# A change to a kernel

A Trainium2 kernel in raw Bass. Each change is traced through the code before it is run; then its result is given, and at the end why.

## The inputs

From the reference program:

~~~python
D_MODEL = 1024
BATCH = 1
SEQ = 256
DEPTH = 2
CTX_LEN = 256
GRID_W = 64
RET_HEADS = 4
RET_DK = 128
RET_DV = 128
RET_W = RET_HEADS * RET_DV
RET_CHUNK = 128
NA_HEADS = 8
NA_DH = 64
NA_W = NA_HEADS * NA_DH
NA_WIN_ROWS = 8
NA_WIN_COLS = 16
NA_ROW_BLOCK = 8
GQA_HEADS = 8
GQA_KV_HEADS = 2
GQA_DH = 64
GQA_W = GQA_HEADS * GQA_DH
GQA_KV_W = GQA_KV_HEADS * GQA_DH
Q_BLOCK = 128
ROPE_THETA = 10000.0
EPS = 1e-6
N_BRANCH = 3
IN_SPLITS = (RET_W, RET_W, RET_W, RET_W, NA_W, NA_W, NA_W, NA_W, GQA_W, GQA_KV_W, GQA_KV_W, GQA_W, N_BRANCH * D_MODEL)
IN_COLS = 4 * RET_W + 4 * NA_W + 2 * GQA_W + 2 * GQA_KV_W + N_BRANCH * D_MODEL
N_MIXERS = 2
N_A = (DEPTH + 1) // 2
N_B = DEPTH // 2
D_FF = 2816
LRU_WIDTH = D_MODEL
LRU_HEADS = 16
LRU_HEAD_DIM = LRU_WIDTH // LRU_HEADS
LRU_C = 8.0
CONV_WIDTH = 4
SG_WIDTH = D_MODEL
SG_HEADS = 8
SG_HEAD_DIM = SG_WIDTH // SG_HEADS
CHUNK = 128
NORM_EPS = 1e-6
_drawn_inputs = setup_inputs
def setup_inputs(seed=0):
    out = dict(first_inputs(seed))
    for name, value in second_inputs(seed + 1).items():
        if name != "x":
            out[name + "_2"] = value
    return out
def setup_inputs(seed=0):
    import zlib
    import numpy as np
    out = dict(_drawn_inputs(seed))
    spreads = {}
    factors = {'norm_w': 2.894,
     'ret_gn_w': 5.487,
     'na_rpb': 8.0,
     'q_norm_w': 8.0,
     'k_norm_w': 8.0,
     'rec_gate_a_b_2': 60.81,
     'rec_gate_x_b_2': 32.919,
     'sg_v_norm_2': 3.601}
    for name, (base, spread) in spreads.items():
        noise = np.random.default_rng([zlib.crc32(name.encode()), seed]).standard_normal(out[name].shape)
        drawn = base * np.exp(spread * noise) if base else spread * noise
        out[name] = jnp.asarray(drawn.astype(out[name].dtype))
    for name, factor in factors.items():
        out[name] = (out[name] * factor).astype(out[name].dtype)
    return out
~~~

## The kernel

This version passes the check below. Parts that the changes do not touch are left out, as marked.

~~~python
from contextlib import ExitStack
import numpy as np
import concourse.bass as bass
from concourse import mybir
F32 = mybir.dt.float32
F32R = mybir.dt.float32r
ALU = mybir.AluOpType
ACT = mybir.ActivationFunctionType
AX_X = mybir.AxisListType.X
P = 128
D = 1024
KC = D // P
SEQ = 256
BOTH = 2 * SEQ
DEPTH = 2
GRID_W = 64
# ... lines 17 to 35 left out
    for layer in range(DEPTH):
# ... lines 37 to 63 left out
    for layer in range(DEPTH):
# ... lines 65 to 76 left out
TILES = tile_order()
NT = len(TILES)
SPLIT_TILES = [t for t, tile in enumerate(TILES) if tile[0] != "ada"]
SPLIT_NO = {t: n for n, t in enumerate(SPLIT_TILES)}
NS = len(SPLIT_TILES)
def column_tile(w, cols):
    return w[:, cols].reshape(KC, P, P).transpose(1, 0, 2).reshape(P, D)
# ... lines 84 to 91 stand in the diff
    for t, (kind, layer, *which) in enumerate(TILES):
        n = which[0]
        cols = slice(P * n, P * n + P)
        if kind == "ada":
            out[t] = a["ada_w"][layer][P * which[1]:P * which[1] + P, D * n:D * n + D]
        elif kind in ("gq", "gg"):
            out[t] = column_tile(a["w_in"][layer], IN_AT[kind] + GQA_COLS[n])
        elif kind in IN_AT:
            out[t] = column_tile(a["w_in"][layer], slice(IN_AT[kind] + P * n, IN_AT[kind] + P * n + P))
# ... lines 101 to 104 left out
        elif kind == "w_out":
            out[t] = column_tile(a[kind][layer], cols)
        elif kind in ("ffn_g", "ffn_u"):
            i = which[1] * P + (D_FF if kind == "ffn_u" else 0)
            out[t] = column_tile(a[f"ffn{n + 1}_w_in_2"][layer], slice(i, i + P))
        elif kind == "ffn_o":
            out[t] = a[f"ffn{n + 1}_w_out_2"][layer][P * which[1]:P * which[1] + P]
        elif kind == "rec_y":
            out[t] = column_tile(a["rec_w_in_2"][0], cols)
        elif kind == "rec_r":
            out[t] = column_tile(a["rec_w_in_2"][0], slice(D + P * n, D + P * n + P))
        elif kind == "rec_o":
            out[t] = column_tile(a["rec_w_out_2"][0], cols)
        elif kind == "sg_u":
            out[t] = column_tile(a["sg_w_in_2"][0], cols)
# ... lines 120 to 134 left out
def lay_out_params(a):
    rows = {
        "c": by_partition(a["c"]), "c_ctx": by_partition(a["c_ctx"]), "ada_b": by_partition(a["ada_b"]),
        "norm_w": by_partition(a["norm_w"]), "ret_gn_w": by_partition(a["ret_gn_w"]),
        "q_norm_w": np.tile(a["q_norm_w"], (1, 2)).T, "k_norm_w": np.tile(a["k_norm_w"], (1, 2)).T,
# ... lines 140 to 148 left out
    return np.ascontiguousarray(np.concatenate([rows[n] for n, _ in PARAMS], axis=1))
# ... lines 150 to 154 left out
def shape_tables():
# ... lines 156 to 164 left out
    rows = {
# ... lines 166 to 171 left out
    return np.concatenate([rows[n].astype(np.float32) for n, _ in CONSTS], axis=1)
# ... lines 173 to 178 left out
class Step:
    def __init__(self, kind, n, rows=None, m_spread=None, spread=None, chunks=None, first=None, last=None,
# ... lines 181 to 185 left out
                 t_use=None, t_uses=None, tile=None, turn=None, u=None, up=None, what=None):
        self.kind, self.n = kind, n
        self.rows, self.m_spread, self.spread = rows, m_spread, spread
        self.chunks, self.first, self.last, self.units, self.how = chunks, first, last, units, how
        self.add_n, self.at, self.b, self.base = add_n, at, b, base
        self.before, self.bias, self.blocks, self.bn_at = before, bias, blocks, bn_at
# ... lines 192 to 195 left out
        self.key_at, self.keys, self.layer, self.live = key_at, keys, layer, live
        self.m, self.m_n, self.mixer, self.norm = m, m_n, mixer, norm
        self.o_use, self.outs, self.part, self.s_use = o_use, outs, part, s_use
        self.slot, self.src, self.t = slot, src, t
        self.t_use, self.t_uses, self.tile, self.turn = t_use, t_uses, tile, turn
        self.u, self.up, self.what = u, up, what
class Schedule:
# ... lines 203 to 210 left out
        self.background = []
# ... lines 212 to 219 left out
    def use(self, bank):
        n = self.uses.get(bank, 0)
        self.uses[bank] = n + 1
        return n
    def add(self, kind, **fields):
        step = Step(kind=kind, n=self.count(kind), **fields)
        self.steps.append(step)
        return step
# ... lines 228 to 264 left out
    def product(self, what, src, n, blocks=KC, parts=(3, 3, 2), **fields):
# ... lines 266 to 287 left out
def schedule_layer(s, layer, h_norm):
# ... lines 289 to 295 left out
        return s.product(what, n=n, **src())
    def key(name, g):
        g.k_job = s_add_evac(proj(name, BOTH), "key", g)
    def value(name, g):
        job = proj(name, BOTH)
        g.v_evac = s.add_after_split("value_rows", job=job, g=g)
        def turn():
            g.v_turn = s.add("value_turn", evac=g.v_evac, g=g, m=s.use("M"))
# ... lines 304 to 318 left out
    def softmax_units(g):
# ... lines 320 to 333 left out
        def turn(u):
            u.t_use = s.use("T")
            s.use("T")
            s.add("turn_probs", u=u)
        def both(u, after):
            def run():
# ... lines 340 to 343 left out
        def ends(u, after):
            def run():
# ... lines 346 to 349 left out
        after = dict(zip(units, units[1:] + [None]))
# ... lines 351 to 364 left out
    def retention_units(g):
        def decay():
            g.decay = s.add("decay", g=g)
        def slot(j):
            def run():
# ... lines 370 to 379 left out
        g.bias = s.add("bias", g=g)
# ... lines 381 to 385 left out
        s.background = softmax_units(g)
# ... lines 387 to 404 left out
        s.background = retention_units(g)
# ... lines 406 to 428 left out
    def norm_job(name, g, what, n):
        job = proj(name, n)
        evac = s.add_after_split("head_evacuate", job=job, what=what, g=g, cols=n)
        def norm():
            st = s.add("head_norm", job=job, what=what, g=g, cols=n, m=s.use("M"), evac=evac,
                       rows=s.count("rows"))
# ... lines 435 to 457 left out
        s.background = [rest, rest, rest] * (c == 0) + softmax_units(g)
# ... lines 459 to 464 left out
    norm = new_norm(s, live if layer == 0 else SEQ)
# ... lines 466 to 468 left out
        square(s, norm, dc, 1, up, after_split=True)
# ... lines 470 to 473 left out
        norm.cols = BOTH
    return norm
def ada_tile(s, section, k):
# ... lines 477 to 480 left out
    s.add("ada_tile", tile=s.tile, u=s.section, k=k)
    s.tile += 1
    if k == KC - 1:
# ... lines 484 to 486 left out
        def turn():
            done.m = s.use("M")
            s.add("ada_turn", u=done)
# ... lines 490 to 496 left out
def norm_mean(s, norm):
    norm.m, norm.rows = s.use("M"), s.count("rows")
    s.add("norm_mean", norm=norm)
def norm_spread(s, norm):
    norm.m_spread = s.use("M")
    s.add("norm_spread", norm=norm)
def square(s, norm, k, chunks, up, after_split=False):
    add = s.add_after_split if after_split else s.add
# ... lines 505 to 507 left out
    st = add("square", norm=norm, k=k, blocks=chunks, up=up, first=i == 0, last=last, slot=i % 2,
             before=norm.units[i - 2] if i >= 3 and norm.add_n != "pe" else None, outs=None,
             add_n=s.count("sq_add") if summed else None)
# ... lines 511 to 513 left out
def follow(s, norm, q, ups, after_split=False):
# ... lines 515 to 519 left out
        norm.gate = (norm.gate or []) + [(2 * q, ups[2 * q + 1])]
        return
    square(s, norm, 2 * q, 2, ups[2 * q + 1], after_split)
def late_squares(s, norm):
    for k, up in norm.gate or []:
        square(s, norm, k, 2, up)
def normed(s, norm, k):
    split = norm.how == "ada"
    st = s.add("normed", norm=norm, k=k, f=s.count("f") if norm.how == "out" else None,
               h=s.count("h") if split else None)
    if split:
        st.how = "act" if norm.layer or k % 2 == 0 else "dve"
        st.at = s.count("shift_" + st.how)
    norm.chunks.append(st)
    return st
def prescale(s, norm, k):
    s.add("prescale", norm=norm, k=k)
def build_schedule():
    s = Schedule()
    norm = new_norm(s, BOTH, adds="dve")
# ... lines 540 to 568 stand in the diff
            s.add("ada_scale", layer=layer)
            rms(s, norm)
            for k in range(KC):
                for i in range(3 * k if k < 1 else k + 2, min(k + 3, KC)):
                    prescale(s, norm, i)
                normed(s, norm, k)
        norm = schedule_layer(s, layer, norm)
    norm.how, norm.layer = "residual", ("final_norm_w", 0)
    rms(s, norm)
    before, norm = norm, new_norm(s, SEQ, "h", ("ffn1_norm", 0), "dve")
    for q in range(KC // 2):
        ups = [normed(s, before, k) for k in (2 * q, 2 * q + 1)]
        follow(s, norm, q, [None] * (2 * q) + ups)
    late_squares(s, norm)
    for layer in range(DEPTH):
        norm = schedule_ffn(s, norm, "h", ("mix_norm", layer), "pool")
        mixer = schedule_recurrent if layer == 0 else schedule_spatial
        norm = mixer(s, norm, ("ffn2_norm", layer))
        norm = schedule_ffn(s, norm, *(("h", ("ffn1_norm", 1), "dve") if layer == 0 else ("out", ("final_norm", 0), "pe")))
    rms(s, norm)
    for k in range(KC):
        normed(s, norm, k)
    assert s.tile == NT
    return s
def schedule_ffn(s, norm, how, weight, adds):
    norm.m, norm.rows = s.use("M"), s.count("rows")
    norm.m_spread = s.use("M")
# ... lines 596 to 598 left out
    after = new_norm(s, SEQ, how, weight, adds)
# ... lines 600 to 606 left out
        s.add("split", t=s.tile + AHEAD - 1)
    late_squares(s, after)
    return after
def schedule_recurrent(s, norm, weight):
    def after_spread(kind, job):
        def run():
# ... lines 613 to 644 left out
def schedule_spatial(s, norm, weight):
    turns = []
    def turn(c):
        turns.append(s.add("sg_turn", c=c, t_use=s.use("T")))
# ... lines 649 to 651 left out
    def first_v(job):
        def run():
# ... lines 654 to 692 left out
    norm = new_norm(s, SEQ, "h", weight, "dve")
# ... lines 694 to 705 left out
def block_kernel(nc, weights, first, params, consts, tokens, rpb, gate_a, gate_x, spatial, spatial_b, out):
# ... lines 707 to 709 left out
    with ctx:
        def sb(name, shape, dt=F32, stack=None):
            return (stack or ctx).enter_context(nc.sbuf_tensor(name, shape, dt))
        def sem(name):
            return ctx.enter_context(nc.semaphore(name))
# ... lines 715 to 723 left out
        con = sb("con", [P, NCONST])
        c_silu = sb("c_silu", [P, KC, 32])
# ... lines 726 to 734 left out
        square = sb("square", [P, 2, BOTH])
        rstd = sb("rstd", [P, BOTH])
# ... lines 737 to 752 left out
        bias = hb("bias", [P, 2, 2, 6 * GRID_W])
# ... lines 754 to 778 left out
        first_tiles = [early[:, i, :] for i in range(10)]
# ... lines 780 to 814 left out
        sg_u = sb("sg_u", [P, KC, SEQ], stack=mixer)
        sg_vt = sb("sg_vt", [P, 2, SEQ], stack=mixer)
        ws = sb("ws", [P, KC, P], stack=mixer)
        ws_t = sb("ws_t", [P, KC, P], stack=mixer)
        ws_b = sb("ws_b", [P, KC, P], stack=mixer)
        mixer.close()
        bank = [ctx.enter_context(nc.psum_tensor(f"bank{i}", [P, 512], F32)) for i in range(8)]
        G, S, T, O, M = bank[0:2], bank[2:4], bank[4:6], bank[6], bank[7]
# ... lines 823 to 836 left out
        m_free = sem("m_free")
        par_landed = sem("par_landed")
        con_landed = sem("con_landed")
        tab_landed = sem("tab_landed")
        first_landed = [sem(f"first_landed{i}") for i in range(KC)]
        shift_dve = sem("shift_dve")
        tok_landed = [sem(f"tok_landed{i}") for i in range(4)]
# ... lines 844 to 850 stand in the diff
        set_up_pool = sem("set_up_pool")
        squared = sem("squared")
# ... lines 853 to 916 left out
        def t_out(use):
            return t_free[use % 2], use // 2 + 1
        def residual_ready(up, k):
# ... lines 920 to 923 left out
            if up.kind == "normed":
                return renormed, k + 1
            if up.kind == "sg_gelu":
                return v_rows, up.c + 1
# ... lines 928 to 937 stand in the diff
                return scaled[:, 1, 0:n]
            return sum_sq[:, 0:n] if st.first else square[:, st.slot, 0:n]
        def rstd_of(norm):
            return scaled[:, 1, 0:SEQ] if norm.how == "v" else rstd[:, 0:norm.cols]
# ... lines 942 to 955 left out
        def gated_out(st):
            return (m_free, st.m + 1) if st.g.branch == "ret" else (o_free, st.g.o_use + 1)
        def key_blocks(u):
            return range(u.key_at // P, u.key_at // P + u.keys // P)
        Q_SCALE = {"na": DH ** -0.5, "ret": 1.0}
        K_SCALE = {"na": 1.0, "ret": float(np.float32(P) ** np.float32(-0.5))}
        DECAY = 3 * P
        ffn_bank = [M, T[0], T[1], O]
        y_jobs = [st.job for st in steps if st.kind == "rec_y"]
        v_jobs = [st.job for st in steps if st.kind == "sg_v"]
        layer_1_turn = {st.u.layer: st.u for st in steps if st.kind == "ada_turn" and st.u.c == 0}
        block = ctx.enter_context(nc.Block())
        @block.sync
        def _(sp):
            for i in range(2):
                sp.dma_start(x[:, 2 * i:2 * i + 2, :], tokens[:, 2 * i:2 * i + 2, :]).then_inc(tok_landed[i], 16)
# ... lines 972 to 978 stand in the diff
            sp.dma_start(con[:, EARLY:], consts[:, EARLY:]).then_inc(tab_landed, 16)
            full = NT // RAW
# ... lines 981 to 992 left out
        def _(pool):
            pool.memset(c_silu[:, :, :], 0.0).then_inc(c_zero, 1)
# ... lines 995 to 997 left out
            def bias_step(st):
# ... lines 999 to 1004 left out
                pool.dma_start(bias[:, slot, :, :], rpb[g.layer, g.c]).then_inc(bias_landed[slot], 16)
# ... lines 1006 to 1010 left out
            def decay_step(st):
# ... lines 1012 to 1021 left out
            def ret_out_step(st):
# ... lines 1023 to 1026 left out
            def rotate_step(st):
                pool.wait_ge(m_free, st.norm.spread.m + 1)
# ... lines 1029 to 1034 left out
                v = m[:, st.dc, 0:st.cols]
                pool.tensor_tensor(v, v, branch_sum[:, st.dc % 2, 0:st.cols], ALU.add).then_inc(added, 1)
            def row_rstd_of(m, n):
# ... lines 1038 to 1048 stand in the diff
            def head_norm_step(st):
                row_rstd_of(st.m, 2 * st.cols // P)
            def square_step(st):
# ... lines 1052 to 1058 left out
            def ffn_step(st):
# ... lines 1060 to 1062 left out
                pool.wait_ge(m_free, st.norm.m_spread + 1)
                def scale_silu(i, r=None):
# ... lines 1065 to 1067 left out
                    pool.tensor_tensor(v, v, rstd[:, 0:SEQ], ALU.mult).then_inc(silu_scaled, 1)
# ... lines 1069 to 1077 left out
            def mixer_parameters(st):
# ... lines 1079 to 1081 left out
                if st.n == 0:
                    pool.memset(gate_w[:, :, :, :], 0.0).then_inc(mix_zero, 1)
                    pool.wait_ge(mix_zero, 1)
                    for i, w in enumerate((gate_a, gate_x)):
                        halves = w.rearrange("(n two) i j -> two i n j", two=2)
                        for j in range(2):
                            at = slice(DH * j, DH * j + DH)
                            pool.dma_start(gate_w[at, i, :, at], halves[j]).then_inc(mix_landed, 16)
                else:
                    pool.dma_start(ws[:, :, :], spatial.rearrange("h p q -> p h q")).then_inc(mix_landed, 16)
                    rows = spatial_b.rearrange("h p -> (h p)").partition_broadcast(P)
                    pool.dma_start(ws_b[:, :, :].rearrange("p h q -> p (h q)"), rows).then_inc(mix_landed, 16)
# ... lines 1094 to 1102 left out
                    .then_inc(a_squared, 1)
            def rec_root_step(st):
                pool.wait_ge(root_out, st.n + 1)
# ... lines 1106 to 1112 stand in the diff
                if st.kind == "scores" and st.u.bias:
                    reader[st.u.g.c % 2] = 2 * st.u.bias_n + 1
                if st.kind in run:
                    run[st.kind](st)
        @block.scalar
        def _(act):
# ... lines 1119 to 1121 left out
            act.dma_start(con[:, 0:EARLY], consts[:, 0:EARLY]).then_inc(con_landed, 16)
            act.wait_ge(par_landed, 16)
            act.wait_ge(c_zero, 1)
            nc.scalar.activation(c_silu[:, :, 0], P_("c"), ACT.Silu).then_inc(set_up_act, 1)
            nc.scalar.activation(c_silu[:, :, 1], P_("c_ctx"), ACT.Silu).then_inc(set_up_act, 1)
            nc.scalar.activation(log_g[:, 0, :], P_("decay"), ACT.Exp).then_inc(set_up_act, 1)
            nc.scalar.activation(lam[:, 0, :], P_("rec_lambda"), ACT.Abs).then_inc(set_up_act, 1)
            act.wait_ge(set_up_act, 4)
            nc.scalar.activation(lam[:, 1, :], lam[:, 0, :], ACT.Exp, scale=-1.0).then_inc(set_up_act, 1)
            act.wait_ge(set_up_act, 5)
            act.wait_ge(set_up_dve, 1)
            nc.scalar.activation(lam[:, 0, :], lam[:, 1, :], ACT.Ln, bias=lam[:, 2, 0:1]).then_inc(set_up_act, 1)
            last = {"gate": None, "decay": None}
            def split_step(st):
                split(st.t, None)
            def ada_pair_step(st):
                act.wait_ge(t_full, st.t_use + 1)
                nc.scalar.activation(pair_rows[:, st.k % 2, :], T[st.t_use % 2][:, 0:SEQ], ACT.Copy)\
                    .then_inc(t_free[st.t_use % 2], 1)
            def ada_rows_step(st):
# ... lines 1142 to 1146 left out
                nc.scalar.activation(rows_of(u), T[u.t_use % 2][:, :], ACT.Copy)\
                    .then_inc(t_free[u.t_use % 2], 1)
            def split(t, r):
# ... lines 1150 to 1154 left out
                if n >= SPLIT:
                    act.wait_ge(tile_used, base + (SPLIT_TILES[n - SPLIT] + 1))
                nc.scalar.activation(w_hi[:, n % SPLIT, :], raw[:, t % RAW, :], ACT.Copy).then_inc(hi_ready, 1)
            def square_step(st):
# ... lines 1159 to 1165 left out
            def split_x_step(st):
                act.wait_ge(*residual_ready(st.up, st.k))
                nc.scalar.activation(h_hi[:, st.k, 0:SEQ], x[:, st.k, 0:SEQ], ACT.Copy, scale=norm_weight(st.norm, st.k))\
                    .then_inc(h_hi_ready, 1)
            def normed_step(st):
# ... lines 1171 to 1177 stand in the diff
                for j in range(2):
                    at = slice(SEQ * j, SEQ * j + SEQ)
                    ins = nc.scalar.activation((m if st.how == "act" else h_hi)[:, k, at], m[:, k, at], ACT.Identity,
                                               bias=ada[:, norm.layer, k, j:j + 1], scale=ada_a[:, k, j:j + 1])
# ... lines 1182 to 1187 left out
            def evacuate_step(st):
# ... lines 1189 to 1191 left out
                scale = (Q_SCALE if st.what == "query" else K_SCALE)[g.branch]
                nc.scalar.activation(dst[:, 0, 0:n], G[st.job.n % 2][:, 0:n], ACT.Copy, scale=scale)\
# ... lines 1194 to 1208 left out
            def merge_gate_step(st):
# ... lines 1210 to 1212 left out
                nc.scalar.activation(merge_tanh[:, st.slot, 0:st.cols], G[st.job.n % 2][:, 0:st.cols], ACT.Tanh,
                                     scale=0.5).then_inc(g_free[st.job.n % 2], 1)
# ... lines 1215 to 1220 left out
            def scores_step(st):
                u = st.u
                for hp in range(2):
                    act.wait_ge(max_ready, 2 * u.n + hp + 1)
                    use, i = u.s_use + hp, stat(u, hp)
                    nc.scalar.activation(probs[:, hp, 0:u.keys], S[use % 2][:, 0:u.keys], ACT.Exp,
                                         bias=row_stat[:, 0, i:i + 1], accum_out=row_stat[:, 1, i:i + 1])\
# ... lines 1228 to 1240 left out
            def decay_step(st):
                g = st.g
                if last["decay"] is not None:
                    act.wait_ge(*s_out(last["decay"].last_scores.s_use))
# ... lines 1245 to 1253 left out
                nc.scalar.activation(decay_s[:, 0, :], abs_dif[:, :], ACT.Exp, scale=lg(0, f)).then_inc(decay_exp, 1)
                nc.scalar.activation(decay_s[:, 1, :], abs_dif[:, :], ACT.Exp, scale=lg(0, b)).then_inc(decay_exp, 1)
# ... lines 1256 to 1309 left out
            def rec_decay_step(st):
                act.wait_ge(gates_ready, st.c + 1)
                act.wait_ge(set_up_dve, 9)
                scale = lam[:, 0, st.c:st.c + 1]
                nc.scalar.activation(th[:, st.c, :], g_a[:, st.c, :], ACT.Tanh, scale=scale).then_inc(decays, 1)
                act.wait_ge(decays, 2 * st.c + 1)
                nc.scalar.activation(g_a[:, st.c, :], g_a[:, st.c, :], ACT.Exp, scale=scale).then_inc(decays, 1)
            def rec_root_step(st):
                act.wait_ge(root_in, st.n + 1)
                nc.scalar.activation(th[:, st.c, :], th[:, st.c, :], ACT.Sqrt, scale=-1.0).then_inc(root_out, 1)
# ... lines 1320 to 1334 left out
            def sg_turn_step(st):
                act.wait_ge(t_full, st.t_use + 1)
                nc.scalar.activation(sg_vt[:, st.c % 2, :], T[st.t_use % 2][:, 0:SEQ], ACT.Copy)\
                    .then_inc(t_free[st.t_use % 2], 1)
            def sg_mix_step(st):
                mix_split(st.c, KC + st.n)
            run = {"split": split_step, "ada_pair": ada_pair_step, "ada_rows": ada_rows_step, "square": square_step,
# ... lines 1342 to 1352 left out
        def _(dve):
# ... lines 1354 to 1367 left out
            def split(t, r=None):
# ... lines 1369 to 1374 left out
            def add_square_step(st):
# ... lines 1376 to 1378 left out
                if st.add_n:
                    dve.wait_ge(sq_added, st.add_n)
# ... lines 1381 to 1392 stand in the diff
                    dve.wait_ge(par_landed, 16)
                at, nw = PARAM_AT["ada_b"], PARAM_AT["norm_w"] + k
                b = par[:, at:at + 2 * KC].rearrange("p (c k) -> p c k", c=2)[:, :, k].unsqueeze(2).to_broadcast([P, 2, 2])
                dst = ada[:, 0, 0:2 * KC, :].rearrange("p (c k) j -> p c k j", c=2)[:, :, k, :]
                dve.tensor_tensor(dst, M[:, 0:4].rearrange("p (c j) -> p c j", c=2), b, ALU.add).then_inc(m_free, 1)
                dve.wait_ge(m_free, st.m + 1)
                dve.scalar_tensor_tensor(out=ada_a[:, k, :], in0=ada[:, 0, KC + k, :], scalar=1.0,
                                         in1=par[:, nw:nw + 1].to_broadcast([P, 2]), op0=ALU.add, op1=ALU.mult)\
                    .then_inc(a_ready, 1)
            def ada_turn_step(st):
# ... lines 1403 to 1408 left out
                sums = M[:, :].rearrange("p (c q h z) -> p q h c z", c=4, q=2, h=2)
                dve.tensor_tensor(dst, sums[:, 0, :, :, 0:2], b, ALU.add).then_inc(ada_part, 1)
                dve.wait_ge(ada_part, u.n + 1)
                dve.tensor_tensor(dst, sums[:, 1, :, :, 0:2], dst, ALU.add).then_inc(m_free, 1)
# ... lines 1413 to 1415 left out
            def ada_scale_step(st):
                at = PARAM_AT["norm_w"] + KC * st.layer
                dve.wait_ge(m_free, ada_m[st.layer])
# ... lines 1419 to 1421 left out
            def norm_mean_step(st):
                norm = st.norm
                mean_rows_of(norm.m, norm.rows, norm.cols // P)
            def norm_spread_step(st):
                norm = st.norm
                dve.wait_ge(m_full, norm.m_spread + 1)
                dve.tensor_copy(rstd_of(norm), M[:, 0:norm.cols]).then_inc(m_free, 1)
            def mean_rows_of(m, rows, n):
                dve.wait_ge(m_full, m + 1)
                if rows:
                    dve.wait_ge(rstd_rows, rows)
                dve.tensor_scalar(row_mean[:, 0:n], M[:, 0:n], EPS, None, ALU.add).then_inc(m_free, 1)
# ... lines 1434 to 1440 left out
            def scaled_product(st, dst, norm=None):
                if norm is not None:
                    dve.wait_ge(m_free, norm.m_spread + 1)
                dve.wait_ge(*complete(st.job))
                dve.tensor_tensor(dst, G[st.job.n % 2][:, 0:SEQ], rstd[:, 0:SEQ], ALU.mult)\
# ... lines 1446 to 1452 left out
            def normed_step(st):
# ... lines 1454 to 1457 left out
                if k == 0:
                    dve.wait_ge(m_free, norm.m_spread + 1)
                if norm.how == "out":
                    dve.scalar_tensor_tensor(out=cols_out[:, k, :], in0=x[:, k, 0:c], scalar=norm_weight(norm, k),
                                             in1=rstd[:, 0:c], op0=ALU.mult, op1=ALU.mult).then_inc(f_ready, 1)
                    return
                elif norm.how == "residual":
                    dve.scalar_tensor_tensor(out=x[:, k, 0:SEQ], in0=x[:, k, 0:SEQ], scalar=norm_weight(norm, k),
                                             in1=rstd[:, 0:SEQ], op0=ALU.mult, op1=ALU.mult).then_inc(renormed, 1)
# ... lines 1467 to 1470 left out
            def ada_normed(st):
                norm, k = st.norm, st.k
# ... lines 1473 to 1479 stand in the diff
                        ins = dve.tensor_scalar(full[:, at], m[:, k, at], ada_a[:, k, j:j + 1], ada[:, 0, k, j:j + 1],
                                                ALU.mult, ALU.add)
# ... lines 1482 to 1486 left out
            def value_turn_step(st):
                dve.wait_ge(m_full, st.m + 1)
                dve.tensor_copy(g_buf(st.g, "v"), M[:, :].rearrange("p (t d) -> p t d", t=4)).then_inc(m_free, 1)
# ... lines 1490 to 1528 left out
            def evacuate_step(st):
# ... lines 1530 to 1532 left out
                scale = (Q_SCALE if st.what == "query" else K_SCALE)[g.branch]
# ... lines 1534 to 1536 left out
            def scores_step(st):
                u = st.u
                banks = [S[(u.s_use + hp) % 2] for hp in range(2)]
                if u.bias:
                    dve.wait_ge(bias_ready, u.g.bias.n + 1)
# ... lines 1542 to 1565 left out
            def turn_out_step(st):
# ... lines 1567 to 1575 left out
                scale = gn_half[:, 4 * g.layer + g.c:4 * g.layer + g.c + 1] if g.branch == "ret" else 0.5
# ... lines 1577 to 1584 left out
            def ret_scores_step(st):
                g, s = st.g, S[st.s_use % 2]
                dve.wait_ge(s_full, st.s_use + 1)
                dve.wait_ge(decay_ready, 2 * g.decay.n + 2)
# ... lines 1589 to 1594 left out
            def ret_out_step(st):
# ... lines 1596 to 1609 left out
            def head_norm_step(st):
                mean_rows_of(st.m, st.rows, 2 * st.cols // P)
            def head_spread_step(st):
# ... lines 1613 to 1617 left out
                dve.scalar_tensor_tensor(out=head_out[:, norm.n % 2, 0:n], in0=head_rows[:, norm.n % 2, 0:n], scalar=w,
                                         in1=M[:, 0:n], op0=ALU.mult, op1=ALU.mult).then_inc(m_free, 1)
            def rotate_step(st):
# ... lines 1621 to 1623 left out
                dve.tensor_tensor(head_sq[:, 0:SEQ], M[:, 0:SEQ], C_("sin"), ALU.mult).then_inc(m_free, 1)
                dve.wait_ge(cos_ready, st.n + 1)
                dve.wait_ge(m_free, st.m + 1)
# ... lines 1627 to 1632 left out
            def ffn_step(st):
# ... lines 1634 to 1673 left out
                dve.wait_ge(m_free, st.norm.m_spread + 1)
# ... lines 1675 to 1733 left out
            def spatial_weights_step(st):
                for i in range(2):
                    dve.wait_ge(t_full, st.t_uses[i] + 1)
                    dve.tensor_copy(ws_t[:, 4 * i:4 * i + 4, :],
                                    T[st.t_uses[i] % 2][:, :].rearrange("p (h d) -> p h d", h=4))\
                        .then_inc(t_free[st.t_uses[i] % 2], 1)
            def sg_mix_step(st):
# ... lines 1741 to 1750 left out
                dve.wait_ge(*s_out(st.s_use))
                dve.wait_ge(u_ready, c + 1)
                dve.tensor_tensor(mix_t[:, c % 2, :], mix_t[:, c % 2, :], sg_u[:, c, :], ALU.mult)\
# ... lines 1754 to 1760 stand in the diff
                   "plain_residual": plain_residual_step, "evacuate": evacuate_step, "scores": scores_step,
                   "scale_probs": scale_probs_step, "turn_out": turn_out_step, "ret_scores": ret_scores_step,
                   "ret_out": ret_out_step, "head_norm": head_norm_step, "head_spread": head_spread_step, "rotate": rotate_step, "ffn": ffn_step,
                   "conv": conv_step_dve, "rec_decay": rec_decay_step, "rec_scan": rec_scan_step,
                   "rec_out": rec_out_step, "spatial_weights": spatial_weights_step, "sg_mix": sg_mix_step}
            for st in steps:
                if st.kind in run:
                    run[st.kind](st)
        @block.tensor
        def _(pe):
            ident = C_("ident")
            def three(dst, w, hi, lo, start, stop, shared=False):
                t, blk = w
                at = slice(P * blk, P * blk + P)
                nc.tensor.matmul(dst, w_hi[:, SPLIT_NO[t] % SPLIT, at], hi, start=start, stop=False, skip_group_check=shared)
                nc.tensor.matmul(dst, w_hi[:, SPLIT_NO[t] % SPLIT, at], lo, start=False, stop=False, skip_group_check=shared)
                return nc.tensor.matmul(dst, w_lo[:, t % RAW, at], hi, start=False, stop=stop, skip_group_check=shared)
            def product_step(st):
# ... lines 1779 to 1808 left out
            def ada_tile_step(st):
                u, k = st.u, st.k
                if k == 0:
                    pe.wait_ge(set_up_act, 2)
                    if u.t_use >= 2:
                        pe.wait_ge(t_free[u.t_use % 2], u.t_use // 2)
                pe.wait_ge(raw_landed[st.tile % RAW], 16 * (st.tile // RAW + 1))
                for j in range(2):
                    strip = 32 * (2 * (k % 2) + j)
                    ins = nc.tensor.matmul(T[u.t_use % 2][strip:strip + 32, :], c_silu[:, k, :],
                                           raw[:, st.tile % RAW, 512 * j:512 * j + 512], start=(k < 2),
                                           stop=(k >= KC - 2), skip_group_check=True)
# ... lines 1821 to 1823 left out
            def ada_pair_step(st):
                k, use = st.k, st.t_use
                if k == 0:
                    pe.wait_ge(set_up_act, 2)
# ... lines 1828 to 1843 stand in the diff
                    ins = nc.tensor.matmul(M[:, 2 * c:2 * c + 2], pair_rows[:, k % 2, P * c:P * c + P], C_("parts"),
                                           start=True, stop=True)
                ins.then_inc(m_full, 1)
            def ada_turn_step(st):
                u = st.u
                pe.wait_ge(*t_out(u.t_use))
                pe.wait_ge(m_free, u.m)
                for c in range(4):
                    ins = nc.tensor.transpose(M[:, P * c:P * c + P], rows_of(u)[:, P * c:P * c + P],
                                              ident)
                ins.then_inc(m_full, 1)
            m_waited, mix_waited = [0], [0]
            def m_base(job):
                return 0 if job.tile < TILES.index(("w_out", 1, 0)) else KC
            def norm_mean_step(st):
                norm_mean(st.norm)
            def norm_spread_step(st):
                norm_spread(st.norm)
            def norm_mean(norm):
                c, halves = norm.cols, norm.units[0].blocks
                if norm.m:
                    pe.wait_ge(m_free, norm.m)
                if norm.add_n == "pe":
                    units = norm.units
                elif norm.units[-1].add_n is not None:
                    units = [norm.units[0]]
                    pe.wait_ge(sq_added, norm.units[-1].add_n + 1)
                else:
                    units = [norm.units[0], norm.units[-1]]
                    pe.wait_ge(sq_added, norm.units[-2].add_n + 1)
                if norm.add_n != "pe":
                    squares = [square_of(u)[:, c * j:c * j + c] for u in units for j in range(halves)]
                    if units[-1].add_n is None:
                        pe.wait_ge(squared, units[-1].n + 1)
                    for b in range(c // P):
                        for i, v in enumerate(squares):
                            ins = nc.tensor.matmul(M[:, b:b + 1], v[:, P * b:P * b + P], C_("ones"),
                                                   start=i == 0, stop=i == len(squares) - 1)
                    ins.then_inc(m_full, 1)
                    return
                for u in units:
                    pe.wait_ge(squared, u.n + 1)
                    for j in range(halves):
                        for b in range(c // P):
                            v = square_of(u)[:, c * j + P * b:c * j + P * b + P]
                            ins = nc.tensor.matmul(M[:, b:b + 1], v, C_("ones"), start=(u.first and j == 0 and b == 0),
                                                   stop=(u.last and j == halves - 1), skip_group_check=True)
                ins.then_inc(m_full, 1)
            def norm_spread(norm):
                pe.wait_ge(rstd_rows, norm.rows + 1)
                pe.wait_ge(m_free, norm.m_spread)
                for b in range(norm.cols // P):
                    ins = nc.tensor.matmul(M[:, P * b:P * b + P], row_rstd[:, b:b + 1].to_broadcast([P, P]), ident,
                                           start=True, stop=True)
                ins.then_inc(m_full, 1)
            def value_turn_step(st):
                pe.wait_ge(*evacuated(st.evac.job))
                pe.wait_ge(m_free, st.m)
# ... lines 1902 to 1933 left out
            def values_step(st):
                u = st.u
                g = u.g.kv if u.g.branch == "gqa" else u.g
                for hp in range(2):
                    pe.wait_ge(*t_out(u.t_use + hp))
                if u.first and u.g.o_use:
                    pe.wait_ge(o_free, u.g.o_use)
                pe.wait_ge(m_free, g.v_turn.m + 1)
# ... lines 1942 to 1950 left out
            def turn_out_step(st):
# ... lines 1952 to 1954 left out
                pe.wait_ge(o_free, g.ret_out.o_use + 1)
                pe.wait_ge(m_free, st.m)
# ... lines 1957 to 1970 left out
            def ret_out_step(st):
                g = st.g
                pe.wait_ge(*s_out(g.last_scores.s_use))
                pe.wait_ge(m_free, g.v_turn.m + 1)
# ... lines 1975 to 1983 left out
            def head_norm_step(st):
                pe.wait_ge(*evacuated(st.job))
                pe.wait_ge(m_free, st.m)
# ... lines 1987 to 1990 left out
            def head_spread_step(st):
                pe.wait_ge(rstd_rows, st.norm.rows + 1)
                pe.wait_ge(m_free, st.m)
# ... lines 1994 to 1998 left out
            def rotate_step(st):
                pe.wait_ge(m_free, st.norm.spread.m + 1)
                pe.wait_ge(m_free, st.m)
# ... lines 2002 to 2070 left out
            def spatial_weights_step(st):
                pe.wait_ge(ws_cut, 1)
                pe.wait_ge(ffn_added, 4 * 3)
                for i in range(2):
                    u = st.t_uses[i]
                    pe.wait_ge(t_free[u % 2], u // 2)
                    for h in range(4):
                        ins = nc.tensor.transpose(T[u % 2][:, P * h:P * h + P], ws[:, 4 * i + h, :], ident)
                    ins.then_inc(t_full, 1)
            def sg_turn_step(st):
                pe.wait_ge(v_normed, st.c + 1)
                pe.wait_ge(t_free[st.t_use % 2], st.t_use // 2)
                for b in range(2):
                    ins = nc.tensor.transpose(T[st.t_use % 2][:, P * b:P * b + P], sg_v[:, st.c, P * b:P * b + P],
                                              ident)
                ins.then_inc(t_full, 1)
            def sg_mix_step(st):
                pe.wait_ge(*t_out(st.turn.t_use))
                pe.wait_ge(s_free[st.s_use % 2], st.s_use // 2)
                for b in range(2):
# ... lines 2091 to 2097 stand in the diff
                   "head_spread": head_spread_step, "rotate": rotate_step, "ffn": ffn_step, "rec_gates": rec_gates_step,
                   "spatial_weights": spatial_weights_step, "sg_turn": sg_turn_step, "sg_mix": sg_mix_step}
            for st in steps:
                if st.kind in run:
                    run[st.kind](st)
def kernel(**inputs):
    from concourse import bacc
    from concourse.bass_utils import run_bass_kernel_spmd
    a = {name: np.ascontiguousarray(v) for name, v in inputs.items()}
    arrays = {
# ... lines 2108 to 2111 left out
        "tokens": np.concatenate([a["x"][0], a["ctx"][0]]).T.reshape(KC, P, BOTH).transpose(1, 0, 2),
# ... lines 2113 to 2118 left out
    arrays = {name: np.ascontiguousarray(v) for name, v in arrays.items()}
# ... lines 2120 to 2124 left out
    return np.ascontiguousarray(r.results[0]["out"].transpose(2, 1, 0)).reshape(1, SEQ, D)
~~~

## The check

Each version is built for the chip and then run in the instruction-level simulator with its race detector on. The run must end, and the outputs must be finite and agree with the reference within bounds. A version can fail by a data race, a semaphore race, a deadlock, NaN or inf, wrong values, a read of memory that it has not written, or a refusal by the build. The simulator fills memory that was never written with NaN and refuses most reads of bytes that still belong to an earlier tile. The race detector takes semaphore waits and drains, with what follows from them, as order. Queue order serves between TensorE's matmuls and transposes, except in the row-tile case below; on another engine it does not order a compute instruction's write after an earlier compute instruction's read, whatever the distance. It also counts as data races, when nothing orders them, two engines on one PSUM bank and 32-partition quadrant, reads included; two matmuls from different row tiles of one tiling mode into one bank and quadrant; and two Pool instructions in which different Q7 cores both read or both write the same 16 partitions, the cores being counted from each operand's start partition. A wait on an engine's compute instruction covers its earlier compute instructions. Most reads of SBUF or PSUM bytes last written under another tensor's name are refused, padding included.

## Change 1, to the kernel above

~~~diff
--- before.py
+++ after.py
@@ -84,8 +84,8 @@
 def out_tile(w, q):
     return w[:, 2 * P * q:2 * P * (q + 1)].reshape(4, P, 2, P).transpose(1, 2, 0, 3).reshape(P, D)
 def lay_out_first(a):
-    tiles = [column_tile(a["ada_w"][0], slice(D * c + P * k, D * c + P * k + P)) for k in range(KC) for c in range(2)]
-    return np.stack(tiles)
+    w = a["ada_w"][0][:, :2 * D].reshape(2, 4, P, 2, KC, P)
+    return w.transpose(4, 0, 2, 1, 3, 5).reshape(2 * KC, P, D)
 def lay_out_weights(a):
     out = np.empty((NT, P, D), np.float32)
     gqa_rows = np.concatenate(GQA_COLS)
@@ -540,29 +540,52 @@
     for k in range(KC):
         square(s, norm, k, 1, Step("tokens", k // 2))
     norm.how, norm.layer = "ada", 0
+    pairs = {}
     def pair(k):
-        st = s.add("ada_pair", k=k, t_use=s.use("T"))
-        st.m = s.use("M")
-    for k in range(KC - 1):
-        pair(k)
-        if k == 2:
-            norm_mean(s, norm)
-        if k == 3:
-            norm_spread(s, norm)
-            for i in range(KC):
-                prescale(s, norm, i)
-            for i in range(k + 1):
-                normed(s, norm, i)
-        if k > 3:
-            normed(s, norm, k)
-        if k == 5:
-            s.add("split", t=SPLIT_TILES[0])
+        pairs[k] = s.add("ada_pair", k=k, t_use=s.use("T"))
+    def turn(k):
+        s.add("pair_turn", u=pairs[k], k=k, m=s.use("M"))
+    def scale(*ks):
+        for k in ks:
+            prescale(s, norm, k)
+    pair(0)
+    norm_mean(s, norm)
+    pair(1)
+    s.add("split", t=SPLIT_TILES[0])
+    norm_spread(s, norm)
+    turn(0)
+    pair(2)
+    turn(1)
+    scale(0, 1)
+    turn(2)
+    scale(2)
+    normed(s, norm, 0)
+    pair(3)
+    turn(3)
+    scale(3, 4)
+    normed(s, norm, 1)
+    normed(s, norm, 2)
+    scale(5)
+    pair(4)
+    turn(4)
+    scale(6)
+    normed(s, norm, 3)
+    scale(7)
+    pair(5)
+    turn(5)
+    normed(s, norm, 4)
+    pair(6)
+    turn(6)
+    normed(s, norm, 5)
     def last_pair():
-        pair(KC - 1)
-        normed(s, norm, KC - 1)
+        pair(7)
+        turn(7)
+        normed(s, norm, 6)
+    def last_chunk():
+        normed(s, norm, 7)
         s.hold = False
         s.split_ahead(0)
-    s.background = [last_pair]
+    s.background = [last_pair, last_chunk]
     for layer in range(DEPTH):
         if layer:
             norm.how, norm.layer = "ada", layer
@@ -844,7 +867,6 @@
         c_zero = sem("c_zero")
         ada_part = sem("ada_part")
         prescaled = sem("prescaled")
-        pool_scaled = sem("pool_scaled")
         shifted = sem("shifted")
         set_up_dve = sem("set_up_dve")
         set_up_act = sem("set_up_act")
@@ -928,10 +950,6 @@
             return ffn_added, up.n + 1
         def rows_of(u):
             return ada_rows[0 if (u.layer, u.c) == ADA_LAST else 1]
-        def scaled_by_norm(norm, k):
-            if norm.layer == 0 and k >= 4:
-                return pool_scaled, k - 3
-            return prescaled, 4 * norm.layer + k + 1
         def square_of(st):
             n = st.blocks * st.norm.cols
             if st.norm.add_n == "pe" and st.k == 6:
@@ -972,7 +990,7 @@
             for k in range(KC):
                 for c in range(2):
                     sp.dma_start(first_tiles[2 * k + c], first[2 * k + c, :, :]).then_inc(first_landed[k], 16)
-                if k == 4:
+                if k == 1:
                     sp.dma_start(raw[:, 0, :], weights[0, :, :]).then_inc(raw_landed[0], 16)
             for t in range(1, RAW):
                 sp.dma_start(raw[:, t, :], weights[t, :, :]).then_inc(raw_landed[t], 16)
@@ -1038,11 +1056,6 @@
                 pool.wait_ge(m_free, m + 1)
                 pool.tensor_tensor(row_rstd[:, 0:n], row_mean[:, 0:n], neg_half[:, 0:1].to_broadcast([P, n]), ALU.pow)\
                     .then_inc(rstd_rows, 1)
-            def prescale_step(st):
-                if st.norm.layer or st.k < 4:
-                    return
-                pool.wait_ge(m_free, st.norm.m_spread + 1)
-                pool.tensor_tensor(m[:, st.k, :], x[:, st.k, :], rstd[:, :], ALU.mult).then_inc(pool_scaled, 1)
             def norm_mean_step(st):
                 pool.wait_ge(set_up_pool, 2)
                 row_rstd_of(st.norm.m, st.norm.cols // P)
@@ -1106,7 +1119,7 @@
                 pool.wait_ge(gated_ready, st.n + 1)
                 v = g_x[:, st.c, :]
                 pool.tensor_tensor(v, v, th[:, st.c, :], ALU.mult).then_inc(bx_ready, 1)
-            run = {"square": square_step, "prescale": prescale_step, "norm_mean": norm_mean_step, "head_norm": head_norm_step, "bias": bias_step, "decay": decay_step, "ret_out": ret_out_step,
+            run = {"square": square_step, "norm_mean": norm_mean_step, "head_norm": head_norm_step, "bias": bias_step, "decay": decay_step, "ret_out": ret_out_step,
                    "rotate": rotate_step, "merge": merge_step,
                    "ffn": ffn_step, "rec_gates": rec_gates_step, "rec_decay": rec_decay_step, "rec_root": rec_root_step}
             for st in steps:
@@ -1171,7 +1184,7 @@
                 norm, k = st.norm, st.k
                 if norm.how != "ada":
                     return
-                act.wait_ge(*scaled_by_norm(norm, k))
+                act.wait_ge(prescaled, KC * norm.layer + k + 1)
                 act.wait_ge(a_ready, KC + 2 if norm.layer else k + 1)
                 if norm.layer:
                     act.wait_ge(m_free, layer_1_turn[1].m + 1)
@@ -1381,12 +1394,10 @@
                 dve.tensor_tensor(sum_sq[:, 0:n], sum_sq[:, 0:n], square_of(st), ALU.add).then_inc(sq_added, 1)
             def prescale_step(st):
                 norm, k = st.norm, st.k
-                if norm.layer == 0 and k >= 4:
-                    return
                 if k == 0:
                     dve.wait_ge(m_free, norm.m_spread + 1)
                 dve.tensor_tensor(m[:, k, :], x[:, k, :], rstd[:, :], ALU.mult).then_inc(prescaled, 1)
-            def ada_pair_step(st):
+            def pair_turn_step(st):
                 k = st.k
                 dve.wait_ge(m_full, st.m + 1)
                 if k == 0:
@@ -1473,7 +1484,7 @@
                 full = m[:, k, :]
                 if st.how == "dve":
                     full = scaled[:, st.at % 2, :]
-                    dve.wait_ge(*scaled_by_norm(norm, k))
+                    dve.wait_ge(prescaled, KC * norm.layer + k + 1)
                     dve.wait_ge(a_ready, k + 1)
                     for j in range(2):
                         at = slice(SEQ * j, SEQ * j + SEQ)
@@ -1754,7 +1765,7 @@
                     .then_inc(mix_ready, 1)
                 mix_low(c, KC + st.n)
             run = {"split": lambda st: split(st.t), "add_square": add_square_step, "prescale": prescale_step,
-                   "ada_pair": ada_pair_step, "ada_turn": ada_turn_step, "ada_scale": ada_scale_step, "norm_mean": norm_mean_step,
+                   "pair_turn": pair_turn_step, "ada_turn": ada_turn_step, "ada_scale": ada_scale_step, "norm_mean": norm_mean_step,
                    "norm_spread": norm_spread_step, "normed": normed_step, "value_turn": value_turn_step,
                    "split_x": split_x_step, "rec_y": rec_y_step, "sg_v": sg_v_step, "sg_u": sg_u_step,
                    "ffn_residual": ffn_residual_step, "gate": gate_step, "merge": merge_step, "gated_residual": gated_residual_step,
@@ -1828,16 +1839,17 @@
                 pe.wait_ge(first_landed[k], 32)
                 if use >= 2:
                     pe.wait_ge(t_free[use % 2], use // 2)
-                for c in range(2):
-                    for i in range(KC):
-                        strip = 32 * (i % 4)
-                        ins = nc.tensor.matmul(T[use % 2][strip:strip + 32, P * c:P * c + P], c_silu[:, i, :],
-                                               first_tiles[2 * k + c][:, P * i:P * i + P], start=(i < 4), stop=(i >= 4),
-                                               skip_group_check=True)
+                for i in range(KC):
+                    strip = 32 * (i % 4)
+                    rows = first_tiles[2 * k + i // 4][:, SEQ * (i % 4):SEQ * (i % 4) + SEQ]
+                    ins = nc.tensor.matmul(T[use % 2][strip:strip + 32, 0:SEQ], c_silu[:, i, :], rows, start=(i < 4),
+                                           stop=(i >= 4), skip_group_check=True)
                 ins.then_inc(t_full, 1)
+            def pair_turn_step(st):
+                k = st.k
                 if k == 0:
                     pe.wait_ge(con_landed, 16)
-                pe.wait_ge(*t_out(use))
+                pe.wait_ge(*t_out(st.u.t_use))
                 if st.m:
                     pe.wait_ge(m_free, st.m)
                 for c in range(2):
@@ -2091,7 +2103,7 @@
                     ins = nc.tensor.matmul(S[st.s_use % 2][:, P * b:P * b + P], sg_vt[:, st.c % 2, P * b:P * b + P],
                                            ws_t[:, st.c, :], start=True, stop=True)
                 ins.then_inc(s_full, 1)
-            run = {"product": product_step, "ada_pair": ada_pair_step, "ada_tile": ada_tile_step, "ada_turn": ada_turn_step, "norm_mean": norm_mean_step,
+            run = {"product": product_step, "ada_pair": ada_pair_step, "pair_turn": pair_turn_step, "ada_tile": ada_tile_step, "ada_turn": ada_turn_step, "norm_mean": norm_mean_step,
                    "norm_spread": norm_spread_step, "value_turn": value_turn_step, "scores": scores_step,
                    "turn_probs": turn_probs_step, "values": values_step, "turn_out": turn_out_step,
                    "ret_scores": ret_scores_step, "ret_out": ret_out_step, "head_norm": head_norm_step,
~~~

### Trace

1. Hunks in order.
 - `lay_out_first`: DRAM layout of the 16 first tiles.
 - `build_schedule`: `ada_pair` is split into `ada_pair` and `pair_turn`. `norm_mean`, `norm_spread`, `split`, prescales and normeds move, and the background list gets a second entry.
 - Semaphore `pool_scaled` and helper `scaled_by_norm` are removed.
 - Sync queue: `raw[:, 0, :]` loads after k == 1.
 - Pool `prescale_step` is removed, along with its `run` entry.
 - ACT and DVE normed wait on `prescaled, KC * norm.layer + k + 1`.
 - DVE prescale does all eight chunks. The DVE pair step is renamed `pair_turn_step`.
 - PE: eight matmuls of N = 256 into `T[use % 2]`. The transposition into M becomes its own step, which takes `con_landed` with it. The `run` entry follows.

2. Layout. Rows are a*512 + b*128 + p and columns are c*1024 + k*128 + q. `transpose(4, 0, 2, 1, 3, 5)` gives [k, a, p, b, c, q], so tile 2k+a, partition p, column 256b + 128c + q. PE reads `first_tiles[2 * k + i // 4][:, SEQ * (i % 4):...]`. For i = 0 this is tile 2k at columns 0:256; for i = 5 it is tile 2k+1 at 256:512; for i = 7 it is 768:1024. The output column is 128c + q, as the reader `pair_rows[:, k % 2, P * c:...]` expects. The values agree.

3. Accumulation in T. Does a start clear another strip? Each strip is one 32-partition quadrant, and i = 0..3 start one each. The zero region on trn2 is bank times written quadrants, per the Trainium skill's PSUM page. i = 4..7 add over the same 256 columns. N = 256 fits one bank. This is legal and right.

4. T and `pair_rows` reuse. PE order is pair0, mean, pair1, spread, turn0, pair2, turn1, turn2, pair3, turn3, pair4, turn4 and so on. Pair 2 waits `t_free[0] >= 1`, and pair 7 waits `t_free[1] >= 3`. ACT writes `pair_rows[:, 0]` for pair 2 after `t_full` of pair 2. Turn 0 precedes that pair on PE, so its read is covered. Pair 3 rewrites slot 1 after turn 1, and pair 7 after turn 5. Each turn waits `t_out(st.u.t_use)` for its own copy. Closed.

5. M uses. Mean is 0, spread 1, turn0 2, turn1 3, turn2 4, up to turn7 at 9. PE mean has `if norm.m:` false, and M is then untouched. Spread waits `m_free >= 1` and turn0 waits `m_free >= 2`. DVE takes them in the same order: mean gives 1, the copy to rstd gives 2, turn0 gives 3. The Pool power step waits `m_free >= 1`. No cycle appears.

6. Prescales. The order is 0,1,2,3,4,5,6,7, so `prescaled` reads k+1 at layer 0. At layer 1 the loop gives 0,1,2 and then k+2, so 8+k+1 matches. The removed Pool wait was on `m_spread + 1`. DVE has that wait at k == 0 and only DVE writes these chunks now. Normed k is always queued after prescale k and turn k (normed 0 after turn 2, normed 6 after turn 7), so neither `prescaled` nor `a_ready` can block in a cycle.

7. Background. `last_pair` queues pair 7, turn 7 and normed 6; `last_chunk` queues normed 7. With parts (3, 3, 2), one entry after each part would place them before blocks 6 and 7. The body of `product` is left out, so how entries are taken cannot be checked.

8. Early split. ACT and DVE split tile `SPLIT_TILES[0]` after pair 1. Its raw load moves earlier on the sync queue and has no wait in front of it, so nothing hangs. Whether `w_hi` or `w_lo` shares bytes with `first_tiles` 10 to 15 stands in lines left out (780 to 814).

9. Moved wait. Before, PE's k == 0 pair step held `pe.wait_ge(con_landed, 16)`, and everything later on PE stood behind it, `norm_mean` included. Now that line is in `pair_turn_step`, run first at turn(0). Which constants does PE read before turn(0)?
 - pair(0) and pair(1) read `c_silu` and `first_tiles`, with no constants.
 - `norm_mean` has `nc.tensor.matmul(M[:, b:b + 1], v[:, P * b:P * b + P], C_("ones"), ...)`.
 - `norm_spread` reads `ident`, which is `C_("ident")`.
 Both constants lie in `con`, filled by `act.dma_start(con[:, 0:EARLY], ...).then_inc(con_landed, 16)` or by the later sync load under `tab_landed`.

10. Does another wait carry `con_landed` to PE by then?
 - PE pair 0 waits `set_up_act >= 2`. ACT reaches that after `par_landed` and `c_zero`. ACT issued the con DMA earlier, but issue is not landing: the Trainium skill's DMA page says only the full completion increment shows that the data landed.
 - `first_landed[0] >= 32` counts other DMAs on the sync queue, and nothing orders ACT's con DMA before them.
 - PE `norm_mean` waits `sq_added` and possibly `squared`. These are squares of x, which need tokens and no constants in the printed lines.
 - `t_free` is not waited on before use 2.
 - `norm_spread` waits `rstd_rows >= 1` (Pool, after `set_up_pool` and `m_free`) and `m_free >= 1`. That chain starts from the mean matmul itself.
 The set-up lines of DVE and Pool are partly left out (1354 to 1367, 995 to 997), and a `con_landed` wait among DVE's would close it. The printed DVE turn step takes even `par_landed` only at k == 0, which points away from an early wait on tables.

11. What follows. The con DMA write and PE's reads of "ones" in `norm_mean` are ordered by nothing printed. Would the read meet unwritten bytes? The con DMA is issued near the start, while PE first waits for two 512 KiB tiles, token data and sums of eight squares. The data has most likely landed by then, so the detector would report the missing order, rather than the simulator a read of unwritten bytes.

12. Weighing. Layout, PSUM use, counts and slots hold. The one fault found is the `con_landed` wait that now stands behind two readers. It does not depend on the schedule, because the order edge itself is missing. The expected first failure is a data race between the con DMA and the mean matmul on PE. An unseen set-up wait is the remaining way to a pass.

Verdict before the run: it fails with a data race (chance of passing: 17 in 100).

### Result

The version failed with a data race.

~~~text
RaceCondition: Single-core race (core 0)
READ(con) without proper synchronization with prior op WRITE(con) that updates con_landed to 16, but this READ only waited on con_landed >= 0. The prior op is SDMA packets on HWDGE queue of Activation (qActDynamicHW) engines 0,1,2,3,4,5,6,7,8,9,10,11,12,13,14,15 (#3 on engine 0).
Prior Instruction I-659 : ACT DMACopy out=[dt.float32@con_set:[[1221, 128], [1, 133]]] in=[dt.float32@in_consts_set:[[1221, 128], [1, 133]]] queue=qActDynamicHW mode=Copy oob_is_err=True cce_op=AluOpType.bypass single_packet=False ant_dge_precooked=True  update:S[con_landed]+=16
Current Instruction I-7162 :  PE Matmult wait:S[squared]>=8 out=[dt.float32@bank7_set:[[512, 128], [1, 1]]] in=[dt.float32@con_set+128:[[1221, 128], [1, 1]], dt.float32@scaled_set:[[1024, 128], [1, 128]]] start_tensor_calc=True stop_tensor_calc=False tile_size=(128, 128) tile_position=(0, 0) 
~~~

## Trying a fix

Steps 9 to 11 found this fault. The message's PE Matmult I-7162 reads `con` at column 128 for `bank7`, column 0, and waits only `squared` >= 8: `norm_mean`'s first "ones" product. I-659 is ACT's early `con` load. The wait must precede that product.

~~~diff
--- before.py
+++ after.py
@@ -1848,6 +1848,4 @@
             def pair_turn_step(st):
                 k = st.k
-                if k == 0:
-                    pe.wait_ge(con_landed, 16)
                 pe.wait_ge(*t_out(st.u.t_use))
                 if st.m:
@@ -1876,4 +1874,6 @@
                 if norm.m:
                     pe.wait_ge(m_free, norm.m)
+                else:
+                    pe.wait_ge(con_landed, 16)
                 if norm.add_n == "pe":
                     units = norm.units
~~~

The first mean has `norm.m` equal to 0, so PE waits for the full `con_landed` before any read of `con`. `norm_spread` and every `pair_turn` stand later on PE and are covered. The load waits for nothing from PE, so no cycle arises. No count or buffer changes. The remaining risk is a second fault hidden so far, in the earlier split or in how the two background entries are taken, both resting on left-out lines. Chance of passing: 80 in 100.

The patched version passed the check.

The run confirms that a full `con_landed` wait before PE's first mean removes the race; the version was not run on a chip. This cures the fault. The new order of pairs and turns stays, but PE may now wait for the constants before pair 1. The cause's "waits only `squared`" holds for the matmul's attached wait alone: `pe.wait_ge(sq_added, norm.units[-2].add_n + 1)` stands before it. The claim that the load waits for nothing from PE rested on ACT's left-out lines 1119 to 1121; the patched run ended, so the new wait closes no cycle.

## Why change 1 failed

The rule is in the Trainium skill's DMA page: only the full completion increment shows that the data landed. Before the change, the wait in PE's k == 0 `ada_pair` step stood in the queue ahead of `norm_mean` and `norm_spread`, and so covered both. A chip has the same hazard, since the matmul could read stale `con` bytes. How often that would happen was not run.

The trace in hindsight. The forecast was right, and by the real cause. Steps 9 and 10 decided it.

Step 6's "only DVE writes these chunks now" is true of the prescales alone: ACT's `normed_step` also writes `m` where `st.how == "act"`, at layer 0 for even k, after its wait on `prescaled`. Step 12's "does not depend on the schedule" is true of run-time timing only: the fault needs the new step order, in which `build_schedule` puts `norm_mean` before `turn(0)`.

Step 10's "possibly `squared`" is settled: the matmul did wait for `squared`. Its doubt about set-up waits in left-out lines is settled too, since none supplied the order. Steps 7 and 8 rested on left-out lines, and step 10's "points away" was a guess. The patched version passes with the background entries and the early split unchanged.

To carry over. When a step is split and its one-time wait on a DMA goes with one half, list every reader of that buffer on the same engine in the new queue order, and check that this wait, or another that carries the same order, still stands before the first of them.
